# A change to a kernel

A Trainium2 kernel in raw Bass. Each change is traced through the code before it is run; then its result is given, and at the end why.

## The inputs

From the reference program:

~~~python
D_MODEL = 1024
BATCH = 1
SEQ = 256
DEPTH = 2
REL_BUCKETS = 32
REL_MAX_EXACT = 16
REL_MAX_DIST = 128
ATTN_HEADS = 8
GLA_HEADS = 4
GLA_DK = 64
GLA_DV = 128
GLA_RANK = 16
GLA_TAU = 16.0
GLA_CHUNK = 64
SWA_HEADS = ATTN_HEADS
SWA_KV_HEADS = 2
SWA_DH = 64
SWA_WINDOW = 128
MOBA_HEADS = ATTN_HEADS
MOBA_KV_HEADS = 2
MOBA_DH = 128
MOBA_BLOCK = 256
MOBA_TOPK = 3
MOBA_Q_CHUNK = 32
EPS = 1e-6
A_WIDTH = GLA_HEADS * GLA_DV
B_WIDTH = SWA_HEADS * SWA_DH
C_WIDTH = MOBA_HEADS * MOBA_DH
EVEN_WIDTH = A_WIDTH + B_WIDTH
EVEN_SPLITS = (GLA_HEADS * GLA_DK, GLA_HEADS * GLA_DK, A_WIDTH, GLA_RANK, A_WIDTH,
               B_WIDTH, SWA_KV_HEADS * SWA_DH, SWA_KV_HEADS * SWA_DH, B_WIDTH)
EVEN_COLS = 2832
ODD_SPLITS = (C_WIDTH, MOBA_KV_HEADS * MOBA_DH, MOBA_KV_HEADS * MOBA_DH, C_WIDTH)
ODD_COLS = 2560
N_EVEN = (DEPTH + 1) // 2
N_ODD = DEPTH // 2
PLE_DIM = 256
N_EVEN_2 = (DEPTH + 1) // 2
N_ODD_2 = DEPTH // 2
DA_HEADS = 4
DA_HEAD_DIM = 64
ROPE_THETA = 500000.0
def setup_inputs(seed=0):
    out = dict(first_inputs(seed))
    for name, value in second_inputs(seed + 1).items():
        if name != "x":
            out[name + "_2"] = value
    for name, value in third_inputs(seed + 2).items():
        if name != "x":
            out[name + "_3"] = value
    return out
def setup_inputs(seed=0):
    import zlib
    import numpy as np
    out = dict(_drawn_inputs(seed))
    spreads = {}
    factors = {'c_ln_b_2': 2.748,
     'attn_norm_g_3': 2.7,
     'mla_q_norm_g_3': 8.0,
     'mla_kv_norm_g_3': 8.0,
     'ffn_norm_g_3': 4.087,
     'final_norm_g_3': 2.979}
    for name, (base, spread) in spreads.items():
        noise = np.random.default_rng([zlib.crc32(name.encode()), seed]).standard_normal(out[name].shape)
        drawn = base * np.exp(spread * noise) if base else spread * noise
        out[name] = jnp.asarray(drawn.astype(out[name].dtype))
    for name, factor in factors.items():
        out[name] = (out[name] * factor).astype(out[name].dtype)
    return out
~~~

## The kernel

This version passes the check below. Parts that the changes do not touch are left out, as marked.

~~~python
import concourse.bass as bass
from concourse import mybir
F32 = mybir.dt.float32
F32R = mybir.dt.float32r
I32 = mybir.dt.int32
U32 = mybir.dt.uint32
ALU = mybir.AluOpType
ACT = mybir.ActivationFunctionType
AX_X = mybir.AxisListType.X
ENG = mybir.EngineType
ds = bass.ds
P = 128
# ... lines 13 to 75 left out
    def next(self, sem, by=1):
        self.passed[sem.num] = self.passed.get(sem.num, 0) + by
        return sem, self.passed[sem.num]
# ... lines 79 to 97 left out
SIGNALS = (
    "added angled angles_made bias_loaded bias_made centred chosen_made cleared conv_high conv_low "
# ... lines 100 to 137 left out
        self.ps = nc.alloc_psum_tensor("ps", [P, 8, 512], F32)
# ... lines 139 to 202 left out
def split_low(V, k, flow, c, i=0, halves=(0, 1)):
# ... lines 204 to 209 left out
def wait_split(T, flow, c, i=0):
# ... lines 211 to 215 left out
    T.e.matmul(out, x[0], w[0], start=start, stop=False, **more)
    T.e.matmul(out, x[0], w[1], start=False, stop=False, **more)
    return T.e.matmul(out, x[1], w[0], start=False, stop=stop, **more)
def high_times(T, out, x, w, start, **more):
    T.e.matmul(out, x[0], w[0], start=start, stop=False, **more)
    T.e.matmul(out, x[0], w[1], start=False, stop=False, **more)
def low_times(T, out, x, w, stop, **more):
    return T.e.matmul(out, x[1], w[0], start=False, stop=stop, **more)
def wait_high(T, k, short=0):
    T.e.wait_ge(k.s["parts_high"], T.passed[k.s["parts_low"].num] - short)
def wait_low(T, k, short=0):
# ... lines 227 to 230 left out
def split_low_next(V, k, c, halves=(0, 1)):
# ... lines 232 to 236 left out
def turn_pe(T, k, src, tiles, k_tiles, freed="parts_low", at=0):
# ... lines 238 to 242 left out
        for n, kt in enumerate(ks):
# ... lines 244 to 259 left out
        for n, kt in enumerate(ks):
# ... lines 261 to 264 left out
def turn_dve(V, k, tiles, k_tiles, dst, gain=None, at=0, k0=0):
# ... lines 266 to 269 left out
        for n, kt in enumerate(ks):
# ... lines 271 to 278 left out
def newton(V, k, out, var, scratch, done=None):
# ... lines 280 to 303 left out
        kt = 2 * b + n
# ... lines 305 to 307 left out
def turn_pair(T, k, b, turned="turned"):
    turn_columns(T, k, b, 0)
    T.tell(turn_columns(T, k, b, 1), k.s[turned])
def turn_first(T, k, turned="turned"):
    turn_pair(T, k, 0, turned)
    turn_pair(T, k, 1, turned)
def turn_last(T, k, t, turned="turned"):
# ... lines 315 to 319 left out
    turn_dve(V, k, TWO, 4, k.xT, gain, at=4)
def turn_last_dve(V, k, gain):
    turn_dve(V, k, TWO, 4, tuple(part[:, 4:8, :] for part in k.xT), gain, at=6, k0=4)
def first_products(T, k, sem, bank):
# ... lines 324 to 329 left out
    def high_products(t, kts):
        for kt in kts:
            high_times(*terms(t, kt), t == 0 and kt == 0, skip_group_check=True)
    def low_products(t, kts):
        for kt in kts:
# ... lines 335 to 365 left out
def first_chunk_pe(T, k):
    T.tell(first_products(T, k, k.s["added"], 0), k.main.used)
# ... lines 368 to 444 left out
def scale_twice_dve(V, k, ahead=None):
# ... lines 446 to 489 left out
def meta_products_pe(T, k, c, kts):
    for kt in kts:
# ... lines 492 to 497 left out
def meta_sum_dve(V, k, n, mat, width=CW):
# ... lines 499 to 503 left out
    for kt in range(KT):
# ... lines 505 to 528 left out
        self.bank, self.turned = k.ps[:, 4 + par, :], k.ps[:, 6 + par, 0:2 * P]
# ... lines 530 to 547 left out
def dense_pe(T, k, u):
# ... lines 549 to 551 left out
    sem, parts = k.s["added"], k.s["parts_low"]
    def products(f, c, m, kts):
        for kt in kts:
# ... lines 555 to 558 left out
    def high_products(m, kts):
        for kt in kts:
# ... lines 561 to 563 left out
    def low_products(m, kts):
        for kt in kts:
# ... lines 566 to 639 left out
        T.tell(sums(1, t, 0, c, stop=True), k.s["ffn_made"])
    sums(0, 0, 1, c)
    T.tell(sums(1, 0, 1, c, stop=True), k.s["ffn_made"])
# ... lines 643 to 653 left out
def skip_split_low(V, k, flow, c, i=0):
# ... lines 655 to 735 left out
def heads_made(T, k):
    for name in ("heads_v", "heads_a"):
        if T.passed.get(k.s[name].num):
            T.e.wait_ge(k.s[name], T.passed[k.s[name].num])
def two_heads(src, base, dh, dst):
    rows = dst.shape[0]
    return [([(src(t)[:, base + (h + u) * dh:base + (h + u + 1) * dh], P) for u in range(2) for t in range(NT)],
# ... lines 743 to 754 left out
class Jobs:
    def __init__(self, T, k, jobs, banks):
        self.jobs, self.banks = jobs, banks
        self.base = {name: T.passed.get(k.s[name].num, 0) for name in ("heads_v", "heads_a")}
        for n in range(len(jobs)):
            T.next(k.s["heads_a" if n % 2 else "heads_v"])
    def pe(self, T, k, part):
        nb = len(self.banks)
        for n in part:
            sources, _ = self.jobs[n]
            if n >= nb:
                name = "heads_a" if (n - nb) % 2 else "heads_v"
                T.e.wait_ge(k.s[name], self.base[name] + (n - nb) // 2 + 1)
# ... lines 768 to 773 left out
def heads_made_first(T, k, jobs, n):
    T.e.wait_ge(k.s["heads_v"], jobs.base["heads_v"] + (n + 1) // 2)
    if n > 1:
        T.e.wait_ge(k.s["heads_a"], jobs.base["heads_a"] + n // 2)
# ... lines 778 to 780 left out
def jobs_act(A, k, jobs, banks, part):
    for n in part:
        turned = A.next(k.s["heads_turned"])
        if n % 2:
            A.e.wait_ge(*turned)
            A.tell(A.e.copy(*job_copy(k, banks, n, jobs[n])), k.s["heads_a"])
def jobs_dve(V, k, jobs, banks, part):
    for n in part:
        turned = V.next(k.s["heads_turned"])
        if n % 2 == 0:
            V.e.wait_ge(*turned)
            V.tell(V.e.tensor_copy(*job_copy(k, banks, n, jobs[n])), k.s["heads_v"])
def head_pairs(src, base, dst):
    return [([(src(t)[:, base + (p + u) * P:base + (p + u + 1) * P], P) for u in range(2) for t in range(NT)],
# ... lines 795 to 831 left out
        bank, at = self.outs[h % 2]
# ... lines 833 to 845 left out
    bank, at = a.prob[h % 2]
# ... lines 847 to 921 left out
    bank, at = a.prob[h % 2]
# ... lines 923 to 953 left out
def scale_pair_dve(V, k, a, s):
    p = (s - 3) // 2
    if s < 3 or s % 2 == 0:
        return
    V.e.wait_ge(*V.next(k.s["inverse_out"]))
    V.tell(V.e.tensor_tensor(a.pair_rows(p), a.pair_out(k, p), a.pair_rows(p), ALU.mult),
           k.s["pair_scaled"])
# ... lines 961 to 1075 left out
def chunk_pe(T, k, m, tiles, after=None, within=None, bank=None):
# ... lines 1077 to 1080 left out
        evac = T.next(k.s["evac"])
# ... lines 1082 to 1089 left out
        for kt in range(KT if t < NT else 0):
# ... lines 1091 to 1110 left out
def half_pe(T, k, n, part, fresh=False):
    c, t, bank = T.chunk, n % NT, n % 3
    high, low = k.xT
    if part == 0:
        wait_split(T, k.main, c)
        if n >= 3:
            T.e.wait_ge(*T.next(k.s["added"]))
# ... lines 1118 to 1123 left out
        for kt in pair:
            high_times(*terms(kt), kt == 0)
        wait_low(T, k, 1 - part)
        for kt in pair:
            ins = low_times(*terms(kt), kt == 3)
    else:
        for kt in pair:
# ... lines 1131 to 1135 left out
    if n == 7 and part == 1:
        T.next(k.s["added"], 3)
def half_dve(V, k, n, banks=None):
    t, cols = n % NT, slice(512 * (n // 2 % 2), 512 * (n // 2 % 2 + 1))
    if t == 0:
        V.e.wait_ge(*V.next(k.s["half_made"]))
    else:
        V.e.wait_ge(k.main.used, V.chunk + 1)
        V.chunk += 1
    V.tell(V.e.tensor_tensor(k.h[:, t, cols], k.h[:, t, cols], k.ps[:, n % 3 if banks is None else banks[n], :],
                             ALU.add), k.s["added"])
def last_halves_pe(T, k, router=False, fresh=True):
    added = k.s["added"]
    for n in (4, 5, 6):
        for part in range(2):
            half_pe(T, k, n, part, fresh and n == 4)
    T.e.wait_ge(added, T.passed[added.num] + 2)
# ... lines 1153 to 1157 left out
    for part in range(2):
        half_pe(T, k, 7, part)
def last_halves_dve(V, k, c, gain, banks=None):
    half_dve(V, k, 4, banks)
    half_dve(V, k, 5, banks)
    split_low_next(V, k, c)
    half_dve(V, k, 6, banks)
    turn_first_dve(V, k, gain)
    half_dve(V, k, 7, banks)
# ... lines 1167 to 1189 left out
class Even:
    def __init__(self, k):
# ... lines 1192 to 1205 left out
        self.jobs = head_pairs(lambda t: self.qe[:, t, :], 0, self.qeT) + \
# ... lines 1207 to 1227 left out
EVEN_BANKS, SWA_BANKS = (2, 3), (5, 2)
# ... lines 1229 to 1236 left out
    evac = T.next(k.s["evac"])
# ... lines 1238 to 1243 left out
        for kt in range(4 * half, 4 * half + 4):
# ... lines 1245 to 1263 left out
    V.e.scalar_tensor_tensor(gate, gate, 1.0, got, ALU.add, ALU.mult).then_inc(k.s["evac"], 1)
# ... lines 1265 to 1268 left out
    for kt in range(KT):
# ... lines 1270 to 1286 left out
def gla_scores_pe(T, k, g):
    heads_made(T, k)
# ... lines 1289 to 1318 left out
def even_pe(T, k):
# ... lines 1320 to 1334 left out
    def after4(t):
        if t == 0:
            T.e.wait_ge(*T.next(k.s["ke_made"]))
            Jobs(T, k, g.jobs, EVEN_BANKS).pe(T, k, range(2))
# ... lines 1339 to 1348 left out
    jobs = Jobs(T, k, g.swa_jobs, SWA_BANKS)
    def after7(j):
        if j == 1:
            T.e.wait_ge(*T.next(k.s["copied"]))
            T.e.wait_ge(k.s["evac"], T.passed[k.s["evac"].num] + 1)
            jobs.pe(T, k, range(2))
        if j == 3:
            heads_made_first(T, k, jobs, 2)
            step_pe(T, k, a, 0)
    gate_chunk_pe(T, k, 7, after7)
    def after8(j):
        if j == 0:
            jobs.pe(T, k, range(2, 3))
# ... lines 1362 to 1364 left out
    heads_made(T, k)
# ... lines 1366 to 1381 left out
def even_act(A, k):
# ... lines 1383 to 1412 left out
    jobs_act(A, k, g.jobs, EVEN_BANKS, range(2))
# ... lines 1414 to 1453 left out
def even_dve(V, k):
    g, ps, s = Even(k), k.ps, k.s
    a = g.swa(k)
    evac = V.passed.get(s["evac"].num, 0)
# ... lines 1458 to 1481 left out
    jobs_dve(V, k, g.jobs, EVEN_BANKS, range(2))
# ... lines 1483 to 1530 left out
    V.chunk = 11
# ... lines 1532 to 1548 left out
    turn_dve(V, k, TWO, 4, k.xT, at=1)
# ... lines 1550 to 1558 left out
    half_dve(V, k, 0)
    split_low_next(V, k, 13)
    half_dve(V, k, 1)
    turn_dve(V, k, TWO, 4, tuple(part[:, 4:8, :] for part in k.xT), at=5)
    half_dve(V, k, 2)
    split_low_next(V, k, 14)
    half_dve(V, k, 3)
    split_low_next(V, k, 15)
    last_halves_dve(V, k, 16, "norm1")
class Odd:
    def __init__(self, k):
        self.pr = pr = k.tokens(0, 2560)
        self.qT, self.kT = k.area(3072, 8, SEQ), k.area(5120, 2, SEQ)
        self.jobs = two_heads(lambda t: pr[:, t, :], 1024, P, self.kT) + \
# ... lines 1573 to 1581 left out
def odd_pe(T, k):
    o = Odd(k)
    a = o.steps(k)
    jobs = Jobs(T, k, o.jobs, (2,))
# ... lines 1586 to 1589 left out
    def after6(t):
        if t == 0:
            T.e.wait_ge(k.s["evac"], k_evac)
            jobs.pe(T, k, range(1))
    chunk_pe(T, k, 6, TWO, after6)
    def turn_heads(m):
        T.e.wait_ge(k.s["evac"], k_evac + m - 5)
        jobs.pe(T, k, range(m - 6, m - 5))
    def after(m, t):
        if t == 0:
            if m == 7:
                T.e.wait_ge(*T.next(k.s["bias_loaded"], 32))
            heads_made_first(T, k, jobs, m - 5)
# ... lines 1603 to 1606 left out
        chunk_pe(T, k, m, TWO, lambda t, m=m: after(m, t), lambda m=m: turn_heads(m))
    T.e.wait_ge(*T.next(k.s["evac"], 2))
    jobs.pe(T, k, range(4, 5))
    T.e.wait_ge(k.s["outed"], T.passed[k.s["outed"].num] + 1)
    turn_pe(T, k, k.mix_tile, TWO, 4)
    heads_made(T, k)
# ... lines 1613 to 1628 left out
def odd_act(A, k):
# ... lines 1630 to 1642 left out
    jobs_act(A, k, o.jobs, (2,), range(1))
    evac_act(A, k, o.pr, 6, r=r)
    for m in (7, 8, 9):
        split_high_next(A, k, c0 + m + 2, (0,))
        jobs_act(A, k, o.jobs, (2,), range(m - 6, m - 5))
# ... lines 1648 to 1653 left out
    jobs_act(A, k, o.jobs, (2,), range(4, 5))
# ... lines 1655 to 1668 left out
def odd_dve(V, k):
    o = Odd(k)
    a = o.steps(k)
    c0, evac = V.chunk, V.passed[k.s["evac"].num]
# ... lines 1673 to 1677 left out
    jobs_dve(V, k, o.jobs, (2,), range(1))
    V.e.wait_ge(*V.next(k.s["bias_loaded"], 32))
    for m in (7, 8, 9):
        jobs_dve(V, k, o.jobs, (2,), range(m - 6, m - 5))
        for part in range(2):
# ... lines 1683 to 1687 left out
    jobs_dve(V, k, o.jobs, (2,), range(4, 5))
    turn_dve(V, k, TWO, 4, k.xT)
    V.chunk = c0 + 10
    for s in (6, 7, 8, 9):
# ... lines 1692 to 1695 left out
        if s == 8:
            half_dve(V, k, 0)
            split_low_next(V, k, c0 + 13)
            half_dve(V, k, 1)
    half_dve(V, k, 2)
    turn_dve(V, k, TWO, 4, tuple(part[:, 4:8, :] for part in k.xT), at=3)
    half_dve(V, k, 3)
# ... lines 1703 to 1710 left out
def block1_act(A, k):
# ... lines 1712 to 1715 left out
    deferred_act(A, k, "norm1", k.s["added"], 6, 8)
# ... lines 1717 to 1719 left out
    deferred_act(A, k, "first", k.s["added"], 6, 8, twice=True)
# ... lines 1721 to 1739 left out
    ang, turns, part = (k.wide[:, 1, at:at + 16].rearrange("p (t f) -> p t f", t=NT) for at in (832, 880, 896))
# ... lines 1741 to 1807 left out
class Mixer:
    def __init__(self, k):
        self.pr = pr = k.tokens(0, 3072)
        self.qT, self.kT = k.area(0, 4, SEQ), k.area(1024, 4, SEQ)
        self.both = k.area(4096, NT, 4, 256).rearrange("p t h (c e) -> p t h c e", c=2)
        self.jobs = head_pairs(lambda t: pr[:, t, :], 0, self.qT) + head_pairs(lambda t: pr[:, t, :], 512, self.kT)
# ... lines 1814 to 1825 left out
MIXER_BANKS = (3, 4, 5, 6)
# ... lines 1827 to 1839 left out
def mixer_pe(T, k):
# ... lines 1841 to 1844 left out
        chunk_pe(T, k, n, TWO, bank=2 if n == 2 else None)
    jobs = Jobs(T, k, m.jobs, MIXER_BANKS)
    def after4(t):
        if t == 1:
            T.e.wait_ge(*T.next(k.s["qk_roped"]))
            jobs.pe(T, k, range(4))
    chunk_pe(T, k, 4, TWO, after4)
    def after5(t):
        if t == 0:
            heads_made(T, k)
# ... lines 1855 to 1858 left out
        chunk_pe(T, k, n, TWO, lambda t, n=n: step_pe(T, k, a, 2 * (n - 5) + t))
# ... lines 1860 to 1866 left out
    turn_pe(T, k, k.mix_tile, TWO, 4, at=5)
# ... lines 1868 to 1870 left out
        for part in range(2):
            half_pe(T, k, n, part, n == 0)
    T.e.wait_ge(*T.next(k.s["conv_low"]))
    last_halves_pe(T, k, fresh=False)
def mixer_act(A, k):
# ... lines 1876 to 1887 left out
    jobs_act(A, k, m.jobs, MIXER_BANKS, range(4))
# ... lines 1889 to 1910 left out
def mixer_dve(V, k):
# ... lines 1912 to 1916 left out
    c0, evac = V.chunk, V.passed[k.s["evac"].num]
# ... lines 1918 to 1930 left out
    jobs_dve(V, k, m.jobs, MIXER_BANKS, range(4))
# ... lines 1932 to 1956 left out
    turn_dve(V, k, TWO, 4, k.xT, at=5)
# ... lines 1958 to 1965 left out
    V.chunk = c0 + 12
    half_dve(V, k, 0)
# ... lines 1968 to 1971 left out
    half_dve(V, k, 1)
    split_low_next(V, k, c0 + 15)
    half_dve(V, k, 2)
    half_dve(V, k, 3)
# ... lines 1976 to 1988 left out
        for kt in range(KT):
# ... lines 1990 to 2033 left out
def ple_act(A, k, gain, twice=False):
# ... lines 2035 to 2060 left out
    added = A.passed.get(k.s["prod_out"].num, 0)
    A.e.wait_ge(k.s["prod_out"], added + 2)
# ... lines 2063 to 2078 left out
    c0, evac = V.chunk, V.passed[k.s["evac"].num]
# ... lines 2080 to 2100 left out
    turn_dve(V, k, TWO, 2, pT, at=2)
# ... lines 2102 to 2112 left out
    V.chunk = c0 + 5
# ... lines 2114 to 2140 left out
        for part in range(2):
# ... lines 2142 to 2145 left out
    last_halves_pe(T, k, router=True)
# ... lines 2147 to 2186 left out
def spatial_dve(V, k):
# ... lines 2188 to 2190 left out
    c0, evac = V.chunk, V.passed[k.s["evac"].num]
# ... lines 2192 to 2229 left out
    turn_dve(V, k, TWO, 4, k.xT, at=2)
# ... lines 2231 to 2234 left out
    half_dve(V, k, 0)
    turn_dve(V, k, TWO, 4, tuple(part[:, 4:8, :] for part in k.xT), at=4)
    meta_parts_dve(V, k)
    for n in range(1, 4):
        half_dve(V, k, n)
        if n in (1, 3):
            split_low_next(V, k, c0 + 11 + n // 2)
    for n in (4, 5):
        half_dve(V, k, n)
    split_low_next(V, k, c0 + 13)
    half_dve(V, k, 6)
    router_operand_dve(V, k, 0)
    half_dve(V, k, 7)
# ... lines 2248 to 2268 left out
        kt = 4 * half + n
# ... lines 2270 to 2276 left out
        kt = 4 * half + 2 + n
# ... lines 2278 to 2280 left out
def route_pe(T, k):
    r, ps, s = Route(k), k.ps, k.s
    def scores(kts):
        for t in range(NT):
            for kt in kts:
# ... lines 2286 to 2288 left out
    T.e.wait_ge(s["added"], T.passed[s["added"].num] - 1)
    turn_last(T, k, 0, "heads_turned")
    T.e.wait_ge(s["added"], T.passed[s["added"].num])
# ... lines 2292 to 2306 left out
def route_act(A, k):
# ... lines 2308 to 2310 left out
    A.e.wait_ge(s["added"], A.passed[s["added"].num] + 6)
# ... lines 2312 to 2314 left out
    A.e.wait_ge(*A.next(s["added"], 8))
# ... lines 2316 to 2326 left out
    r, ps, s, sm = Route(k), k.ps, k.s, k.small
# ... lines 2328 to 2417 left out
    return tuple(by_half(part, half) for part in slot_tokens(k, e % 2))
# ... lines 2419 to 2424 left out
def moe_pe(T, k, flow, c0, u0, read=None):
    m, ps, kept = Moe(k), k.ps, (NEXP - 1 if T.again else 0)
    ident = k.const("ident")
    def gather(bank, n):
        for kt in range(4 * n, 4 * n + 4):
# ... lines 2430 to 2442 left out
        for kt in range(4 * n, 4 * n + 4):
# ... lines 2444 to 2501 left out
        before = Round(k, c0, u0, g.n - 1, g.i)
# ... lines 2503 to 2545 left out
    m, ps, more = Moe(k), k.ps, None
    def high(u, bank, n):
        A.e.wait_ge(*A.next(flow.product))
        for kt in range(4 * n, 4 * n + 4):
# ... lines 2550 to 2611 left out
def moe_dve(V, k, flow, c0, u0, gates, place, read=None):
    m, ps, more = Moe(k), k.ps, None
# ... lines 2614 to 2623 left out
        for kt in range(4 * n, 4 * n + 4):
# ... lines 2625 to 2766 left out
def block2_act(A, k):
    mixer_act(A, k)
    load_p_act(A, k, 0)
    deferred_act(A, k, "ffn0", k.s["added"], 6, 8)
    dense_act(A, k, 0)
    deferred_act(A, k, "ple0", k.s["ffn_added"], 2, 4)
    ple_act(A, k, "mix1")
    spatial_act(A, k)
    route_act(A, k)
    load_p_act(A, k, 1)
    more = moe_act(A, k, k.main, A.chunk, 1, lambda: overflow(k, ENG.Activation))
    A.chunk += MOE_CHUNKS
    return more
def block2_dve(V, k):
    mixer_dve(V, k)
    scale_h_dve(V, k)
    dense_dve(V, k, 0)
    dense_out_dve(V, k, 0, 0)
    dense_out_dve(V, k, 1, 0)
    dense_out_dve(V, k, 0, 1)
    turn_first_dve(V, k, "ple0")
    dense_out_dve(V, k, 1, 1)
    turn_last_dve(V, k, "ple0")
    scale_h_dve(V, k)
    ple_dve(V, k, "mix1")
    scale_h_dve(V, k)
    spatial_dve(V, k)
    route_dve(V, k)
    r = Route(k)
    more = moe_dve(V, k, k.main, V.chunk, 1, r.gates, r.place, lambda: overflow(k, ENG.DVE))
    V.chunk += MOE_CHUNKS
    return more
class Third:
    def __init__(self, k):
        w = k.work
        self.pr = pr = k.tokens(0, 2560)
        self.prm = prm = k.proj[0:META, 5120:6368]
        self.meta_rows = k.proj[:, 5120:6368]
        self.meta_values = self.meta_rows[:, 736:1248]
        self.blocks = [(0, META), (META, P), (META + P, P)]
        self.keys = (META + P, KEYS3)
        self.causal = k.const("causal3")
        self.scratch = k.mix[:, :, :].rearrange("p t d -> p (t d)")
        flat = k.wide[:, :, :].rearrange("p t d -> p (t d)")
        self.score, self.keep, self.left = (flat[:, n * 544:n * 544 + sum(self.keys)] for n in range(3))
        self.relu = [self.left, self.keep]
        self.inverse = flat[:, 1536:1792].rearrange("p (t c) -> p t c", t=NT)
        self.inverse_spread = (flat[:, 1792:2048], k.area(8448, SEQ))
        self.wi = k.small[:, 176:192].rearrange("p (t h) -> p t h", t=NT)
        self.best = k.small[:, 160:176].rearrange("p (t e) -> p t e", t=NT)
        self.qiT = k.proj[:, 6880:7904].rearrange("p (h s) -> p h s", h=4)
        self.kiT = k.proj[:, 7904:8176]
        self.index_jobs = head_pairs(lambda t: pr[:, t, :], 512, self.qiT)
        self.cqT = tuple(part[:, 0:512].rearrange("p (k s) -> p k s", k=2) for part in k.smallT)
        self.ckvT = tuple(part[:, 0:KEYS3].rearrange("p (k s) -> p k s", k=1) for part in k.smallT)
        self.kv, self.q = k.area(0, 3, D), k.area(7296, NT, 768)
        self.qT, self.kT = k.area(3072, 8, SEQ), k.area(5120, 8, KEYS3)
        self.mla_jobs = two_heads(lambda t: self.q[:, t, :], 0, 96, self.qT[0:96]) + [
            key_columns(self.kT[0:64, h, :], lambda t, h=h: self.kv[:, t, h * P:h * P + 64]) for h in range(8)]
        self.qsT, self.ksT = self.qiT, k.area(7296, 4, KEYS3)
        self.dsa_jobs = head_pairs(lambda t: pr[:, t, :], 1536, self.qsT) + [
            self.keys_job(self.ksT[:, p, :], 1024 + p * P, 224 + p * P, P) for p in range(4)]
    def keys_job(self, dst, lo, mlo, width):
        return [(self.meta_rows[:, mlo:mlo + width], META)] + [(self.pr[:, t, lo:lo + width], P) for t in range(NT)], dst
    def mla(self, k):
        tile_of = (NT, 0, 1)
        return Steps(
            8, self.keys, lambda h, t: self.qT[0:96, h, t * P:(t + 1) * P], lambda h: self.kT[0:96, h, :],
            lambda h, b: self.kv[:, tile_of[b], h * P + 64:(h + 1) * P], self.blocks,
            96 ** -0.5, lambda h: self.causal, None, 64, (3, 4), ((5, 0), (6, 0)), MLA_OUTS, 7, turned=k.mixT,
            inverse=(self.inverse, self.inverse_spread))
    def dsa(self, k):
        def values(h, b):
            if b == 0:
                return self.meta_values[:, h * 64:(h + 1) * 64]
            return self.pr[:, b - 1, 2048 + h * 64:2048 + (h + 1) * 64]
        def rows(h):
            return slice(64 * (h % 2), 64 * (h % 2 + 1))
        return Steps(
            8, self.keys, lambda h, t: self.qsT[rows(h), h // 2, t * P:(t + 1) * P],
            lambda h: self.ksT[rows(h), h // 2, :], values, self.blocks, 64 ** -0.5, lambda h: self.keep,
# ... lines 2848 to 2854 stand in the diff
    cos, sin = (k.const(f"{name}{half}").rearrange("p (t f) -> p t f", t=NT + 1)[0:rows, t0:t0 + tiles]
                .unsqueeze(2).to_broadcast([rows, tiles, heads, half]) for name in ("cos", "sin"))
    rope(X, x[:, :, :, off:off + half], x[:, :, :, off + half:off + 2 * half], cos, sin, scratch)
def evac3_act(A, k, b3, m, mat=None, width=CW):
    A.e.wait_ge(k.main.used, A.chunk + 1)
    for t in range(NT):
        ins = A.e.activation(b3.pr[:, t, m * CW:(m + 1) * CW], k.ps[:, m % 2, t * CW:(t + 1) * CW], ACT.Copy,
                             scale=scale_of(k)[:, t:t + 1])
    A.tell(ins, k.s["evac"])
    if mat is not None:
        A.tell(A.e.copy(b3.prm[:, mat:mat + width], k.ps[2 * META:3 * META, 2, 0:width]), k.s["meta_wide"])
    A.chunk += 1
def index_pe(T, k, b3, heads):
    for h in heads:
        if h >= 3:
            T.e.wait_ge(*T.next(k.s["relu_made"]))
        half = slice(64 * (h % 2), 64 * (h % 2 + 1))
        at = 0
        for t in range(NT):
            ins = T.e.matmul(k.ps[:, INDEX_BANKS[h % 3], at:at + b3.keys[t]], b3.qiT[half, h // 2, t * P:(t + 1) * P],
                             b3.kiT[half, 0:b3.keys[t]], start=True, stop=True)
            at += b3.keys[t]
        T.tell(ins, k.s["idx_made"])
def index_act(A, k, b3, heads):
    for h in heads:
        A.e.wait_ge(*A.next(k.s["idx_made"]))
        if h >= 2:
            A.e.wait_ge(*A.next(k.s["idx_added"]))
        A.tell(A.e.activation(b3.relu[h % 2], k.ps[:, INDEX_BANKS[h % 3], 0:sum(b3.keys)], ACT.Relu,
                              scale=64 ** -0.5), k.s["relu_made"])
def index_dve(V, k, b3, heads):
    for h in heads:
        V.e.wait_ge(*V.next(k.s["relu_made"]))
        if h:
            V.e.wait_ge(*V.told(k.s["idx_added"]))
        at = 0
        for t in range(NT):
            cols = slice(at, at + b3.keys[t])
            if h:
                ins = V.e.scalar_tensor_tensor(b3.score[:, cols], b3.relu[h % 2][:, cols], b3.wi[:, t, h:h + 1],
                                               b3.score[:, cols], ALU.mult, ALU.add)
            else:
                ins = V.e.tensor_scalar(b3.score[:, cols], b3.relu[0][:, cols], b3.wi[:, t, 0:1], None, ALU.mult)
            at += b3.keys[t]
        V.tell(ins, k.s["idx_added"])
def choose_dve(V, k, b3, s):
    at = (0, b3.keys[0])
    if s == 0:
        V.join()
        V.e.wait_ge(*V.told(k.s["idx_added"]))
        V.step(V.e.tensor_tensor(b3.left, b3.score, b3.causal, ALU.add))
    if s < 8:
        V.join()
        for t in range(NT):
            V.step(V.e.max(b3.best[:, t, :], b3.left[:, at[t]:at[t] + b3.keys[t]]))
        for t in range(NT):
            left = b3.left[:, at[t]:at[t] + b3.keys[t]]
            V.join()
            V.step(V.e.match_replace(left, b3.best[:, t, :], left, TAKEN))
    if s == 8:
        V.join()
        V.step(V.e.tensor_scalar(b3.keep, b3.left, TAKEN, None, ALU.is_equal))
        V.join()
        V.step(V.e.tensor_scalar(b3.keep, b3.keep, -NEG, NEG, ALU.mult, ALU.add))
        V.join()
        V.step(V.e.tensor_tensor(b3.keep, b3.keep, b3.causal, ALU.add))
def small_hn(k):
    scratch = k.mix[:, :, :].rearrange("p t d -> p (t d)")
    return [scratch[:, n * P:(n + 1) * P] for n in range(3)] + [scratch[:, 384:640], scratch[:, 640:896]]
def small_sources(b3):
    return [b3.pr[:, 0, 0:P], b3.pr[:, 1, 0:P], b3.prm[:, 0:P], b3.pr[:, 0, 256:512], b3.pr[:, 1, 256:512]]
def small_norm_act(A, k, b3):
    ss, r = k.small[:, 12:17], k.small[:, 20:25]
    preload(A, k, ACT.Sqrt)
    A.e.wait_ge(*A.told(k.s["evac"]))
    A.e.wait_ge(k.s["meta_sum"], 1)
    A.e.wait_ge(*A.next(k.s["ones_set"]))
    at = SCR
    for n, x in enumerate(small_sources(b3)):
        rows, width = x.shape
        ins = A.e.activation(k.work[0:rows, at:at + width], x, ACT.Square, accum_out=ss[0:rows, n:n + 1])
        at += width
    A.tell(ins, k.s["squared"])
    A.e.wait_ge(*A.next(k.s["var_made"]))
    A.tell(A.e.activation(r, ss, ACT.Sqrt), k.s["root"])
def small_norm_dve(V, k, b3):
    ss, r, tmp = k.small[:, 12:17], k.small[:, 20:25], k.small[:, 28:33]
    V.tell(V.e.memset(ss, 1.0), k.s["ones_set"])
    V.e.wait_ge(*V.next(k.s["squared"]))
    V.e.tensor_scalar(ss[:, 0:3], ss[:, 0:3], 1.0 / P, 1e-6, ALU.mult, ALU.add)
    V.tell(V.e.tensor_scalar(ss[:, 3:5], ss[:, 3:5], 1.0 / 256, 1e-6, ALU.mult, ALU.add), k.s["var_made"])
    newton(V, k, r, ss, tmp)
    V.join()
    for n, (x, hn) in enumerate(zip(small_sources(b3), small_hn(k))):
        rows = x.shape[0]
        ins = V.e.tensor_scalar(hn[0:rows, :], x, r[0:rows, n:n + 1], None, ALU.mult)
    V.tell(ins, k.s["normed"])
def ukv_pe(T, k, b3):
    c = T.chunk
    wait_split(T, k.main, c)
    for n in range(4):
        for t in range(NT):
            x = tuple(part[:, 0, t * P:(t + 1) * P] for part in b3.ckvT)
            ins = times(T, k.ps[:, 3 + n, t * CW:(t + 1) * CW], x, weights(k, c, n * CW, CW), True, True)
        T.tell(ins, k.s["small_made"])
    T.e.wait_ge(k.s["evac"], T.passed[k.s["evac"].num] + 2)
    T.e.wait_ge(k.s["meta_sum"], 2)
    for n in range(2):
        x = tuple(part[:, 0, 2 * P:KEYS3] for part in b3.ckvT)
        ins = times(T, meta_kv(k, n), x, weights(k, c, n * 512, 512), True, True)
    T.tell(ins, k.main.used)
    T.chunk += 1
def meta_kv(k, n):
    return k.ps[0:META, (7, 2)[n], :]
def uq_pe(T, k, b3, part):
    c = T.chunk
    wait_split(T, k.main, c)
    def terms(n, t, kt):
        x = tuple(part[:, kt, t * P:(t + 1) * P] for part in b3.cqT)
        return T, k.ps[:, 3 + n, t * CW:(t + 1) * CW], x, weights(k, c, kt * 768 + n * CW, CW)
    for n in part:
        if n == 0:
            wait_high(T, k)
            for t in range(NT):
                for kt in range(2):
                    high_times(*terms(n, t, kt), t == 0 and kt == 0, skip_group_check=True)
            wait_low(T, k)
        for t in range(NT):
            for kt in range(2):
                if n == 0:
                    ins = low_times(*terms(n, t, kt), kt == 1, skip_group_check=True)
                else:
                    ins = times(*terms(n, t, kt), kt == 0, kt == 1)
        T.tell(ins, k.main.used if n == 2 else k.s["small_made"])
# ... lines 2989 to 3002 stand in the diff
            T.e.wait_ge(k.s["parts_high"], base + n + kt + 1)
        high_times(*terms, kt == 0)
# ... lines 3005 to 3026 stand in the diff
    def products(t, rows, kts):
        out = k.ps[0:rows, 1, t * CW:(t + 1) * CW]
        for kt in kts:
            x = (high[:, kt, t * P:t * P + rows], low[:, kt, t * P:t * P + rows])
            ins = times(T, out, x, weights(k, c, kt * CW, CW), kt == 0, kt == KT - 1)
        return ins
    wait_split(T, k.main, c)
    T.e.wait_ge(*T.next(evac))
    T.e.wait_ge(k.s["pair_scaled"], 2)
    products(0, P, range(KT))
    T.e.wait_ge(k.s["masked_l"], T.passed[k.s["masked_l"].num] + 2)
    pair_step_pe(T, k, mla, 7)
    T.tell(products(1, P, range(KT)), k.s["values_made"])
    pair_step_pe(T, k, mla, 8)
    T.e.wait_ge(k.s["masked_l"], T.passed[k.s["masked_l"].num] + len(mla.score))
    T.e.wait_ge(*T.next(k.s["pool_roped"]))
    T.e.wait_ge(k.s["pair_scaled"], 3)
# ... lines 3044 to 3057 stand in the diff
    b3 = Third(k)
    first_pairs_pe(T, k, THREE)
    chunk_pe(T, k, 1, TWO)
    chunk_pe(T, k, 2, TWO)
    chunk_pe(T, k, 3, TWO)
    T.e.wait_ge(*T.next(k.s["normed"]))
    hn = small_hn(k)
    turn_pe(T, k, lambda t, rows: hn[t][0:rows, :], THREE, 1, at=3)
    chunk_pe(T, k, 4, THREE)
    parts_made(T, k)
    ukv_pe(T, k, b3)
    turn_pe(T, k, lambda t, rows: hn[3 + t], TWO, 2, at=1)
    T.e.wait_ge(*T.next(k.s["small_out"], 4))
    T.e.wait_ge(*T.next(k.s["index_roped"]))
    T.e.wait_ge(*T.next(k.s["pool_roped"]))
    index = Jobs(T, k, b3.index_jobs, INDEX_JOB_BANKS)
    index.pe(T, k, range(2))
    uq_pe(T, k, b3, range(1))
    heads_made(T, k)
    at = 0
    for rows, src in ((META, b3.meta_rows[:, 160:224]), (P, b3.pr[:, 0, 160:224]), (P, b3.pr[:, 1, 160:224])):
        ins = T.e.transpose(k.ps[0:64, INDEX_JOB_BANKS[0], at:at + P], src, k.const("ident"))
        at += rows
    T.tell(ins, k.s["ki_turned"])
    T.e.wait_ge(*T.next(k.s["small_out"]))
    uq_pe(T, k, b3, range(1, 3))
    T.e.wait_ge(*T.next(k.s["ki_copied"]))
    index_pe(T, k, b3, range(4))
    mla_jobs = Jobs(T, k, b3.mla_jobs, MLA_BANKS)
    def after5(t):
        if t == 0:
            index_pe(T, k, b3, range(4, 8))
            T.next(k.s["relu_made"], 3)
        if t == 1:
            T.e.wait_ge(*T.next(k.s["mla_roped"]))
            T.e.wait_ge(k.s["small_out"], T.passed[k.s["small_out"].num])
            mla_jobs.pe(T, k, range(6))
        if t == 2:
            mla_jobs.pe(T, k, range(6, 12))
            T.e.wait_ge(k.s["relu_made"], T.passed[k.s["relu_made"].num])
            at = 0
            for rows, src in ((META, b3.meta_rows[:, 128:160]), (P, b3.pr[:, 0, 128:160]), (P, b3.pr[:, 1, 128:160])):
                ins = T.e.transpose(k.ps[0:32, 6, at:at + P], src, k.const("ident"))
                at += rows
            T.tell(ins, k.s["kr_turned"])
    chunk_pe(T, k, 5, THREE, after5)
    mla, dsa, base = b3.mla(k), b3.dsa(k), T.passed[k.s["parts_low"].num]
    def after6(t):
        if t == 0:
            heads_made(T, k)
            T.e.wait_ge(*T.next(k.s["kr_copied"]))
        pair_step_pe(T, k, mla, t)
    chunk_pe(T, k, 6, TWO, after6)
    def after7(t):
        if t == 1:
            T.e.wait_ge(k.s["meta_sum"], T.passed[k.s["meta_sum"].num] + 1)
        pair_step_pe(T, k, mla, 2 + t)
    chunk_pe(T, k, 7, TWO, after7)
    def after8(t):
        if t == 1:
            T.e.wait_ge(k.s["evac"], T.passed[k.s["evac"].num] + 1)
        pair_step_pe(T, k, mla, 4 + t)
    chunk_pe(T, k, 8, THREE, after8)
# ... lines 3121 to 3132 stand in the diff
def block3_act(A, k):
    b3 = Third(k)
    c0 = A.chunk
    split_high_next(A, k, c0 + 3)
    scaled(A, k)
    A.e.wait_ge(*A.next(k.s["meta_cleared"]))
    evac3_act(A, k, b3, 0, 0, 224)
    evac3_act(A, k, b3, 1)
    small_norm_act(A, k, b3)
    split_high_next(A, k, c0 + 4)
    evac3_act(A, k, b3, 2)
    split_high_next(A, k, c0 + 5)
    evac3_act(A, k, b3, 3)
    turn_act(A, k, THREE, 1, b3.ckvT[0], "kv3", at=3)
    split_high_next(A, k, c0 + 6)
    evac3_act(A, k, b3, 4, 224)
    split_high_next(A, k, c0 + 7)
    for n in range(4):
        cols = slice(n * CW, (n + 1) * CW)
        A.e.wait_ge(*A.next(k.s["small_made"]))
        A.tell(A.e.copy(b3.kv[:, 0:NT, cols], k.ps[:, 3 + n, :].rearrange("p (t w) -> p t w", t=NT)), k.s["small_out"])
    turn_act(A, k, TWO, 2, b3.cqT[0], "q3", at=1)
    jobs_act(A, k, b3.index_jobs, INDEX_JOB_BANKS, range(2))
    A.e.wait_ge(k.main.used, A.chunk + 1)
    for n in range(2):
        ins = A.e.copy(b3.kv[0:META, NT, n * 512:(n + 1) * 512], meta_kv(k, n))
    A.tell(ins, k.s["small_out"])
    A.chunk += 1
    split_high_next(A, k, c0 + 8)
    for n in range(3):
        cols = slice(n * CW, (n + 1) * CW)
        wait_product(A, k, n, 3, k.s["small_made"])
        A.tell(A.e.copy(b3.q[:, :, cols], k.ps[:, 3 + n, :].rearrange("p (t w) -> p t w", t=NT)), k.s["small_out"])
    A.chunk += 1
    index_act(A, k, b3, range(4))
    split_high_next(A, k, c0 + 9)
    index_act(A, k, b3, range(4, 8))
    A.next(k.s["idx_added"], 2)
    preload(A, k, ACT.Exp)
    jobs_act(A, k, b3.mla_jobs, MLA_BANKS, range(12))
    A.e.wait_ge(*A.next(k.s["kr_turned"]))
    A.tell(A.e.copy(b3.kT[64:96, :, :], k.ps[0:32, 6, 0:KEYS3].unsqueeze(1).to_broadcast([32, 8, KEYS3])),
           k.s["kr_copied"])
    evac3_act(A, k, b3, 5, 480)
    mla, dsa = b3.mla(k), b3.dsa(k)
    def step(s):
        inverse_act(A, k, mla, s)
        exp_act(A, k, mla, s)
        spread_act(A, k, mla, s)
        pair_act(A, k, mla, s)
    split_high_next(A, k, c0 + 10, (0,))
    step(0)
    split_high_next(A, k, c0 + 10, (1,))
    step(1)
    evac3_act(A, k, b3, 6)
    split_high_next(A, k, c0 + 11, (0,))
    step(2)
    split_high_next(A, k, c0 + 11, (1,))
    step(3)
    evac3_act(A, k, b3, 7)
    split_high_next(A, k, c0 + 12, (0,))
    step(4)
    split_high_next(A, k, c0 + 12, (1,))
    step(5)
    step(6)
    evac3_act(A, k, b3, 8, 736)
    split_high_next(A, k, c0 + 13, (0,))
    step(7)
    split_high_next(A, k, c0 + 13, (1,))
    A.e.wait_ge(*A.next(k.s["values_made"]))
    for t in range(NT):
        ins = A.e.activation(b3.pr[:, t, 9 * CW:10 * CW], k.ps[:, 1, t * CW:(t + 1) * CW], ACT.Copy,
                             scale=scale_of(k)[:, t:t + 1])
    A.tell(ins, k.s["values_out"])
    step(8)
    inverse_act(A, k, mla, 9)
    jobs_act(A, k, b3.dsa_jobs, DSA_BANKS, range(6))
    exp_act(A, k, dsa, 0)
    pair_act(A, k, mla, 10)
    A.e.wait_ge(k.main.used, A.chunk + 1)
    A.tell(A.e.copy(b3.prm[:, 992:992 + CW], k.ps[2 * META:3 * META, 2, 0:CW]), k.s["meta_wide"])
    A.chunk += 1
    exp_act(A, k, dsa, 1)
    spread_act(A, k, dsa, 1)
    for n in range(4):
        for part in range(2):
            if n % 2 == 1:
                split_high_next(A, k, c0 + 14 + n // 2, (part,))
            inverse_act(A, k, dsa, 2 + 2 * n + part)
            spread_act(A, k, dsa, 2 + 2 * n + part)
            exp_act(A, k, dsa, 2 + 2 * n + part)
            pair_act(A, k, dsa, 2 + 2 * n + part)
    pair_act(A, k, dsa, 10)
    A.chunk += 2
    split_high_next(A, k, c0 + 16)
    split_high_next(A, k, c0 + 17)
    A.chunk += 2
    load_row_act(A, k, "final3")
    deferred_act(A, k, "ffn3", k.s["added"], 6, 8)
    dense_act(A, k, last_layer(A))
    A.e.wait_ge(*A.next(k.s["ffn_added"], 2))
    A.step(square_act(A, k, 0))
    preload(A, k, ACT.Sqrt)
    A.e.wait_ge(*A.next(k.s["ffn_added"], 2))
    A.join()
    A.tell(square_act(A, k, 1), k.s["squared"])
    root_act(A, k, scale_of(k))
    out = k.out.rearrange("b (t p) d -> p (b t) d", p=P)
    gained = gained_of(k)
    scaled(A, k)
    A.step(A.e.activation(k.h[:, 1, :], gained[:, 1, :], ACT.Copy, scale=scale_of(k)[:, 1:2]))
    A.join()
    A.e.dma_start(out[:, 1, :], k.h[:, 1, :]).then_inc(k.s["out_stored"], 16)
def block3_dve(V, k):
    b3 = Third(k)
    c0 = V.chunk
    evac = V.passed[k.s["evac"].num]
    V.next(k.s["evac"], N_IN3)
    split_low_next(V, k, c0 + 3)
    meta_sum_dve(V, k, 0, 0, 224)
    V.e.wait_ge(k.s["evac"], evac + 2)
    small_norm_dve(V, k, b3)
    V.e.tensor_scalar(b3.wi, b3.pr[:, :, 224:232], 8 ** -0.5, None, ALU.mult)
    split_low_next(V, k, c0 + 4)
    split_low_next(V, k, c0 + 5)
    turn_dve(V, k, THREE, 1, b3.ckvT, "kv3", at=3)
    V.e.wait_ge(k.s["evac"], evac + 4)
    rope3(V, k, b3.pr[:, :, 512:1024], 8, 32, 0, b3.scratch[:, 1024:2048])
    V.join()
    V.tell(V.e.memset(k.small[0:1, 222:223], 0.0), k.s["index_roped"])
    split_low_next(V, k, c0 + 6)
    meta_sum_dve(V, k, 1, 224)
    split_low_next(V, k, c0 + 7)
    turn_dve(V, k, TWO, 2, b3.cqT, "q3", at=1)
    jobs_dve(V, k, b3.index_jobs, INDEX_JOB_BANKS, range(2))
    V.e.wait_ge(*V.next(k.s["ki_turned"]))
    for half in range(2):
        ins = V.e.tensor_copy(b3.kiT[64 * half:64 * (half + 1), :], k.ps[0:64, INDEX_JOB_BANKS[0], 0:KEYS3])
    V.tell(ins, k.s["ki_copied"])
    split_low_next(V, k, c0 + 8)
    V.e.wait_ge(*V.next(k.s["small_out"], 8))
    rope3(V, k, b3.q, 8, 16, 0, b3.scratch[:, 1024:2048], step=96, off=64)
    V.join()
    V.tell(V.e.memset(k.small[0:1, 222:223], 0.0), k.s["mla_roped"])
    index_dve(V, k, b3, range(4))
    split_low_next(V, k, c0 + 9)
    index_dve(V, k, b3, range(4, 8))
    jobs_dve(V, k, b3.mla_jobs, MLA_BANKS, range(12))
    mla, dsa = b3.mla(k), b3.dsa(k)
    for s in range(10):
        mask_dve(V, k, mla, s)
        invert_dve(V, k, mla, s)
        if s in (0, 7):
            meta_sum_dve(V, k, 2 + s // 7, 480 + 256 * (s // 7))
# ... lines 3287 to 3296 stand in the diff
    mask_dve(V, k, dsa, 0)
    mask_dve(V, k, dsa, 1)
    meta_sum_dve(V, k, 4, 992)
    pair_dve(V, k, mla, 10)
    for n in range(4):
        for part in range(2):
            mask_dve(V, k, dsa, 2 + 2 * n + part)
            invert_dve(V, k, dsa, 2 + 2 * n + part)
            if n % 2 == 1:
                split_low_next(V, k, c0 + 14 + n // 2, (part,))
            if part == 0 and n >= 1:
# ... lines 3308 to 3315 stand in the diff
    dense_dve(V, k, last_layer(V))
    gained = gained_of(k)
    V.e.wait_ge(*V.next(k.s["final_loaded"], 16))
    for half in range(2):
        cols = slice(half * 512, (half + 1) * 512)
        for t in range(NT):
            dense_out_dve(V, k, t, half)
        V.e.wait_ge(*V.told(k.s["ffn_added"]))
        for t in range(NT):
            V.step(V.e.tensor_tensor(gained[:, t, cols], k.h[:, t, cols], k.wide[:, 0, cols], ALU.mult))
    r = scale_h_dve(V, k)
    V.e.wait_ge(*V.told(k.s["scaled"]))
    V.tell(V.e.tensor_scalar(k.h[:, 0, :], gained[:, 0, :], r[:, 0:1], None, ALU.mult), k.s["final_done"])
def gathers_pool(G, k, turn):
    m, flow, r, first = Moe(k), k.main, Route(k), 1 - turn
    product = turn * MOE_PRODUCTS
    def store(e):
        G.e.wait_ge(flow.kept, turn * (NEXP - 1) + e + 1)
        G.e.dma_start(k.expert_rows[e * SLOTS:(e + 1) * SLOTS, :], m.out(e)).then_inc(k.s["expert_stored"], 16)
    G.e.wait_ge(k.s["scattered"], 16 * 2 * NT)
    for e in range(first, NEXP):
        if e >= 4:
            store(e - 4)
        if e >= first + 2:
            G.e.wait_ge(flow.product, product + 2 + 2 * (e - 2))
        elif not turn:
            G.e.wait_ge(flow.product, 2)
            if e == first + 1:
                G.e.wait_ge(flow.used, k.moe_at + 3 * 6)
        at = e * SEQ + turn * SLOTS
        G.e.dma_start(k.mix[:, e % 2, :], k.slot_rows[at:at + SLOTS, :]).then_inc(k.rows_gathered[e % 2], 16)
    for e in range(NEXP - 4, SUMMED[0]):
        store(e)
    G.e.wait_ge(k.s["expert_stored"], (turn + 1) * 16 * SUMMED[0])
    G.e.wait_ge(*G.next(k.s["ranked"]))
    for n in range(2 * NT):
        G.e.wait_ge(flow.used, k.moe_at + turn * (AHEAD + MOE_CHUNKS) + 3 * (FG * SUMMED[0] + 3 + 2 * n))
        G.e.indirect_dma_start(m.ranked(*divmod(n, NT)), None, k.expert_rows,
                               bass.IndirectOffsetOnAxis(ap=r.row_index[:, n:n + 1], axis=0)).then_inc(
                                   k.s["rank_rows"], 16)
def clear_rows_pool(G, k):
    zero = k.mix[:, 1, :]
    G.e.wait_ge(k.s["ffn_added"], 1)
    G.step(G.e.memset(zero, 0.0))
    G.join()
    for e in range(2 * NEXP):
        G.e.dma_start(k.slot_rows[e * SLOTS:(e + 1) * SLOTS, :], zero).then_inc(k.s["zero_stored"], 16)
    G.e.dma_start(k.expert_rows[SUMMED[0] * SLOTS:SUMMED[0] * SLOTS + 1, :], zero[0:1, :]).then_inc(
        k.s["zero_stored"], 16)
def scatter_pool(G, k):
    r = Route(k)
    G.e.wait_ge(k.s["zero_stored"], 16 * (2 * NEXP + 1))
    G.e.wait_ge(k.s["normed"], 2)
    G.e.wait_ge(k.s["placed"], 1)
    for n in range(2 * NT):
        G.e.indirect_dma_start(k.slot_rows, bass.IndirectOffsetOnAxis(ap=r.slot_index[:, n:n + 1], axis=0),
                               k.mix[:, n % NT, :], None).then_inc(k.s["scattered"], 16)
def experts_pool(G, k):
    scatter_pool(G, k)
    G.e.wait_ge(*G.next(k.s["routed"]))
    more = overflow(k, ENG.Pool)
    gathers_pool(G, k, 0)
    with k.nc.If(more > 0):
        G.e.wait_ge(k.main.moe_added, 4)
        gathers_pool(G, k, 1)
def block3_pool(G, k):
    b3 = Third(k)
    scratch = k.proj[:, 6368:6880]
    evac = N_IN1 + N_ODD + N_IN2 + N_OUT + N_CIN + N_OUT
    meta = b3.prm.unsqueeze(1)
    G.e.wait_ge(k.s["experts_left"], 1)
    G.step(G.e.memset(b3.meta_rows, 0.0))
    G.step(G.e.memset(b3.kv[:, NT, :], 0.0))
    G.tell(G.e.memset(k.probM[:, :, :, :], 0.0), k.s["meta_cleared"])
    G.e.wait_ge(k.s["evac"], evac + 1)
    rope3(G, k, b3.pr[:, :, 160:224], 1, 32, 0, scratch)
    G.join()
    G.e.wait_ge(k.s["meta_sum"], 1)
    rope3(G, k, meta[:, :, 160:224], 1, 32, NT, scratch)
    G.join()
# ... lines 3396 to 3413 left out
    T = Prog(k.nc.tensor, None)
# ... lines 3415 to 3438 left out
    V = Prog(k.nc.vector, k.steps["dve"])
# ... lines 3440 to 3459 left out
    sp, part = k.nc.sync, k.moe_at + MOE_CHUNKS + AHEAD
# ... lines 3461 to 3636 left out
~~~

## The check

Each version is built for the chip and then run in the instruction-level simulator with its race detector on. The run must end, and the outputs must be finite and agree with the reference within bounds. A version can fail by a data race, a semaphore race, a deadlock, NaN or inf, wrong values, a read of memory that it has not written, or a refusal by the build. The simulator fills memory that was never written with NaN and refuses most reads of bytes that still belong to an earlier tile.

## Change 1, to the kernel above

~~~diff
--- before.py
+++ after.py
@@ -2848,7 +2848,7 @@
             None, 64, (3, 4), ((5, 0), (6, 0)), DSA_OUTS, 7, paired=True, turned=tuple(part[:, 4:8, 0:SEQ] for part in k.xT),
             inverse=(self.inverse, self.inverse_spread))
 MLA_OUTS, DSA_OUTS, HALF3_BANKS = (2, 1, 3, 2), (2, 2, 2, 2), (0, 1, 0, 1, 0, 1, 2, 0)
-JOB_BANKS, INDEX_JOB_BANKS, INDEX_BANKS, MLA_BANKS, DSA_BANKS = (3, 4, 5), (0, 6), (6, 7, 0), (3, 4, 5), (3, 4)
+JOB_BANKS, INDEX_JOB_BANKS, INDEX_BANKS, MLA_BANKS, DSA_BANKS = (3, 4, 5), (0, 6), (6, 7, 0), (3, 4, 5), (3, 4, 0)
 def rope3(X, k, x, heads, half, t0, scratch, step=None, off=0):
     rows, tiles, step = x.shape[0], x.shape[1], step or 2 * half
     x = x.rearrange("p t (h d) -> p t h d", d=step)
@@ -2989,14 +2989,14 @@
     if 2 in part:
         T.chunk += 1
         T.next(k.s["small_out"], 3)
-def half3_pe(T, k, n, part, base):
+def half3_pe(T, k, n, kts, base):
     c, t, bank = T.chunk, n % NT, HALF3_BANKS[n]
     parts = k.mixT if n < 4 else tuple(half[:, 4:8, :] for half in k.xT)
-    if part == 0:
+    if 0 in kts:
         wait_split(T, k.main, c)
         if n >= 2 and n != 6:
             T.e.wait_ge(*T.next(k.s["added"]))
-    for kt in range(2 * part, 2 * part + 2):
+    for kt in kts:
         terms = (T, k.ps[:, bank, :], tuple(half[:, kt, t * P:(t + 1) * P] for half in parts),
                  weights(k, c, kt * 512, 512))
         if n % 4 == 0:
@@ -3005,22 +3005,22 @@
         if n % 4 == 0:
             T.e.wait_ge(k.s["parts_low"], base + n + kt + 1)
         ins = low_times(*terms, kt == 3)
-    if part == 1:
+    if 3 in kts:
         T.tell(ins, k.s["half_made"] if t == 0 else k.main.used)
         if t == NT - 1:
             T.chunk += 1
-    if n == 7 and part == 1:
-        T.next(k.s["added"], 3)
+        if n == 7:
+            T.next(k.s["added"], 3)
 def last_halves3_pe(T, k, base):
     added = k.s["added"]
-    for n in (4, 5, 6):
-        for part in range(2):
-            half3_pe(T, k, n, part, base)
+    for kts in (range(3), range(3, 4)):
+        for n in (4, 5):
+            half3_pe(T, k, n, kts, base)
+    half3_pe(T, k, 6, range(4), base)
     T.e.wait_ge(added, T.passed[added.num] + 2)
     turn_first(T, k)
     T.next(k.s["parts_low"], 2)
-    for part in range(2):
-        half3_pe(T, k, 7, part, base)
+    half3_pe(T, k, 7, range(4), base)
 def between_pe(T, k, b3, mla, dsa):
     c, evac = T.chunk, k.s["evac"]
     high, low = k.xT
@@ -3044,14 +3044,15 @@
     jobs = Jobs(T, k, b3.dsa_jobs, DSA_BANKS)
     jobs.pe(T, k, range(2))
     pair_step_pe(T, k, mla, 9)
+    T.e.wait_ge(*T.next(evac))
     jobs.pe(T, k, range(2, 6))
-    heads_made(T, k)
+    heads_made_first(T, k, jobs, 3)
     pair_step_pe(T, k, dsa, 0)
-    T.e.wait_ge(*T.next(evac))
     T.e.wait_ge(*T.next(k.s["meta_sum"]))
     T.e.wait_ge(k.s["pair_scaled"], 4)
     T.tell(meta_products_pe(T, k, c, range(KT)), k.main.used)
     pair_step_pe(T, k, dsa, 1)
+    heads_made(T, k)
     T.e.wait_ge(*T.next(k.s["values_out"]))
     T.chunk += 1
 def block3_pe(T, k):
@@ -3121,12 +3122,10 @@
     between_pe(T, k, b3, mla, dsa)
     for n in range(4):
         for part in range(2):
-            if (n, part) != (3, 1):
-                half3_pe(T, k, n, part, base)
+            half3_pe(T, k, n, range(2 * part, 2 * part + 2), base)
             if (n, part) == (0, 0):
                 T.e.wait_ge(*T.next(k.s["meta_sum"]))
             pair_step_pe(T, k, dsa, 2 + 2 * n + part)
-    half3_pe(T, k, 3, 1, base)
     T.next(k.s["parts_low"], 8)
     last_halves3_pe(T, k, base)
     dense_pe(T, k, last_layer(T))
@@ -3287,10 +3286,12 @@
         if s in (0, 1, 2, 3, 4, 5, 7, 8):
             n = s if s < 6 else s - 1
             split_low_next(V, k, c0 + 10 + n // 2, (n % 2,))
+        if s < 9:
+            scale_pair_dve(V, k, mla, s)
         choose_dve(V, k, b3, s)
         if s == 9:
             jobs_dve(V, k, b3.dsa_jobs, DSA_BANKS, range(6))
-        scale_pair_dve(V, k, mla, s)
+            scale_pair_dve(V, k, mla, s)
         pair_dve(V, k, mla, s)
     V.chunk = c0 + 12
     V.join()
@@ -3308,8 +3309,8 @@
                 half_dve(V, k, n - 1, HALF3_BANKS)
             scale_pair_dve(V, k, dsa, 2 + 2 * n + part)
             pair_dve(V, k, dsa, 2 + 2 * n + part)
+    half_dve(V, k, 3, HALF3_BANKS)
     pair_dve(V, k, dsa, 10)
-    half_dve(V, k, 3, HALF3_BANKS)
     split_low_next(V, k, c0 + 16)
     last_halves_dve(V, k, c0 + 17, "ffn3", HALF3_BANKS)
     scale_h_dve(V, k)
~~~

### Trace

1. Hunks in diff order.
 - `DSA_BANKS` goes from (3, 4) to (3, 4, 0): PSUM banks used by the six `dsa_jobs`.
 - `half3_pe` takes `kts` instead of `part`; semaphores `added`, `half_made`, `main.used`, `parts_high`, `parts_low`.
 - `last_halves3_pe` issues kt 0..2 of n=4 and n=5, then kt 3 of both, then n=6 and n=7 whole; banks 0, 1, 2, 0.
 - `between_pe`: the second `evac` wait moves ahead of jobs 2..5; `heads_made` before dsa step 0 becomes `heads_made_first(T, k, jobs, 3)`; the full `heads_made` comes after dsa step 1.
 - `block3_pe`: half (3, 1) is issued before pair step 9.
 - `block3_dve`: for s < 9 `scale_pair_dve` runs before `choose_dve`.
 - `block3_dve`: `half_dve(3)` runs before `pair_dve(10)`.

2. Job banks. With nb=3 the jobs take 0→3, 1→4, 2→0, 3→3, 4→4, 5→0, provided `job_copy` indexes cyclically as `pe` does; its body is left out. Even jobs are copied by VectorE (`heads_v`), odd ones by ScalarE (`heads_a`). The reuse wait is `name = "heads_a" if (n - nb) % 2 else "heads_v"` with value base + (n-nb)//2 + 1. Job 3 waits for heads_v base+1, which is job 0 (bank 3). Job 4 waits for heads_a base+1, which is job 1 (bank 4). Job 5 waits for heads_v base+2, which is job 2 (bank 0). Reuse among the jobs themselves is ordered.

3. Is bank 0 free at job 2? Chunk 8 accumulates there, and `evac3_act(A, k, b3, 8, 736)` reads `k.ps[:, m % 2, ...]`, bank 0. In `between_pe` the first `T.next(evac)` stands before products into bank 1 and so is chunk 7's. The moved second one is chunk 8's and now precedes `jobs.pe(T, k, range(2, 6))`. ScalarE issues evac 8 before step 7, so no cycle forms. The next user of bank 0 is half n=0, and the full `heads_made` after dsa step 1 waits for jobs 2 and 5 before it. Bank 0 closes.

4. Are the operands of dsa steps 0 and 1 made? `dsa_jobs` is the query pairs followed by four key jobs. Six jobs in all means two query jobs (pairs 0-1, then 2-3) and keys p=0..3 as jobs 2..5. Heads 0 and 1 read `qsT[..., 0, ...]` (job 0) and `ksT[..., 0, :]` (job 2). `heads_made_first(…, 3)` waits heads_v base + (3+1)//2 = base+2, hence jobs 0 and 2, and heads_a base + 3//2 = base+1, hence job 1. The operands are covered.

5. Is the destination of dsa step 0 free? The dsa `Steps` has `(3, 4)` in the place where mla has it too. That this is the score pair fits `T.e.wait_ge(k.s["masked_l"], T.passed[...] + len(mla.score))`, which guards the hand-over to jobs in banks 3 and 4. The other bank arguments are probabilities in 5 and 6, outputs in `DSA_OUTS` bank 2, and 7 for the meta rows. So the scores of head 0 go to bank 3 and of head 1 to bank 4. The last job in bank 3 is now job 3, copied by ScalarE; its completion is heads_a base+2.

6. Which PE waits precede dsa step 0 and imply heads_a base+2? Job 3: heads_v 1. Job 4: heads_a 1. Job 5: heads_v 2. `heads_made_first`: heads_v 2, heads_a 1, both already met. The waits of `meta_sum` and `pair_scaled` 4 stand after step 0, and evac 8 is earlier on ScalarE than the jobs. VectorE's copies of jobs 0 and 2 wait only for `heads_turned` counts, never for ScalarE's copy of job 3. Nothing printed orders the copy of job 3 out of bank 3 before the score matmul into bank 3. A transposed key tile covers 272 columns (META 16 plus 256), and head 0's scores cover 416 in the same bank, so bytes overlap as well. The body of `pair_step_pe` is left out; a masked wait inside it could only speak of mla scores, already masked before the jobs were written.

7. Could queue order save it? TensorE's own order puts the transpose of job 3 before the matmul, but says nothing of ScalarE's read. The Trainium skill's page "PSUM — Partial Sum Buffer" says that engines touching one bank and quadrant need a semaphore between them, since the chip neither arbitrates nor stalls. In the old version the full `heads_made` before step 0 supplied it. Here the finding stands: an unordered read and write of bank 3.

8. Bank 4 at dsa step 1: job 4 is copied by VectorE as heads_v base+3. PE waits `pair_scaled` 4 before the meta products. VectorE issues `scale_pair_dve(V, k, mla, s)` at s=9 after `jobs_dve(... range(6))`, and that queue is strict FIFO in the skill's account, with a pipeline flush between ops. Bank 4 is at least indirectly ordered; it does not help bank 3.

9. `half3_pe` by kts. For n=0..3 the ranges are 0..1 and 2..3, as before. For n=4, kts 0..2 waits `added` once and parts base+5..base+7; n=5 then waits `added` again and reads the same kt 0..2. Then n=4 kt 3 waits base+8, stops and raises `half_made`; n=5 kt 3 raises `used` and advances the chunk. `c = T.chunk` is the same in all four calls. Banks 0 and 1 are distinct, so two open groups do not clear each other's written bits. n=6 begins on the next chunk in bank 2. The `added` count: n=2, 3, 4, 5 give four, then the +2 wait gives 6, n=7 takes one, and 3 more gives 8, matching eight `half_dve` calls. This hunk closes.

10. Half (3, 1) before pair step 9: its parts were waited for by n=0 and its bank 1 is waited for at part 0. VectorE's `half_dve(3)` waits for `main.used`, raised by (3, 1), and no longer sits behind `pair_dve(10)`. n=5 needs that addition, n=4 kt 3 needs `pair_dve(10)`; both come on VectorE without waiting for them. No cycle.

11. The moved `scale_pair_dve` acts at s=3, 5, 7 and, unmoved, at s=9 after the jobs. It waits for `inverse_out` of work whose mask and inversion VectorE already issued; `choose_dve` touches `score`, `left`, `keep` and `best` only. The pair_scaled order stays 1..4. No fault seen.

12. Ranking: bank arithmetic, counters and reordered halves hold. The early dsa step 0 writes bank 3 while ScalarE may still read job 3 from it, and no semaphore closes that. The detector should report this as a data race before any value is compared; the residual doubt is the unseen body of `pair_step_pe`.

Verdict before the run: it fails with a data race (chance of passing: 10 in 100).

### Result

The version failed with a data race.

~~~text
PsumBankConflict: PSUM bank conflict (core 0): Activation READ(ps) and the earlier PE WRITE(ps) both use PSUM bank 3, partitions 0-31, and nothing orders them: the earlier instruction is PE instruction #8970 and engine Activation is only synchronized with PE instructions through #8961.
Prior Instruction I-7828 :  PE Matmult out=[dt.float32@ps_set+1680:[[4096, 128], [1, 272]]] in=[dt.float32@work_set+7296:[[9216, 64], [1, 272]], dt.float32@proj_set+7008:[[8192, 64], [1, 128]]] start_tensor_calc=True stop_tensor_calc=True tile_size=(64, 128) tile_position=(0, 0)  update:S[scored]++1
Current Instruction I-15570 : ACT TensorCopy wait:S[heads_turned]>=36 out=[dt.float32@work_set+7568:[[9216, 128], [1, 272]]] in=[dt.float32@ps_set+1536:[[4096, 128], [1, 272]]]  update:S[heads_a]++1
~~~

## Trying a fix

Step 6 found it. The Activation copy to work_set+7568, adding to heads_a, is job 3's; PE #8970 writes head 0's second score tile at ps_set+1680, bank 3. `heads_made_first(T, k, jobs, 3)` stops at heads_a base+1; a count of 4 asks base+2, still leaving jobs 4 and 5 open.

~~~diff
--- before.py
+++ after.py
@@ -3047,5 +3047,5 @@
     T.e.wait_ge(*T.next(evac))
     jobs.pe(T, k, range(2, 6))
-    heads_made_first(T, k, jobs, 3)
+    heads_made_first(T, k, jobs, 4)
     pair_step_pe(T, k, dsa, 0)
     T.e.wait_ge(*T.next(k.s["meta_sum"]))
~~~

With 4 the waits are heads_v base+2 and heads_a base+2, so jobs 0 to 3 are out before dsa step 0. ScalarE copies job 3 after its transpose alone, so no cycle appears. Bank 4 stays covered: job 4's VectorE copy precedes the fourth `pair_scaled`, awaited before step 1. Bank 0 waits on the full `heads_made`. The remaining risk is a fault in the reordered halves or left-out bodies that this race hid. Chance of passing: 88 in 100.

The patched version failed with a data race.

~~~text
PsumBankConflict: PSUM bank conflict (core 0): PE WRITE(ps) and the earlier DVE READ(ps) both use PSUM bank 4, partitions 0-31, and nothing orders them: the earlier instruction is DVE instruction #1764 and engine PE is only synchronized with DVE instructions through #1763. Two engines may not access one 2048-byte PSUM bank within the same 32-partition quadrant at the same time, reads included and whether or not their bytes overlap (here partitions 0-127 on DVE and 0-127 on PE): the bank is one single-ported RAM per partition and the hardware does not arbitrate. On trn2 the NEFF runs to completion and NRT reports TRAINIUM_NC_ERROR_TYPE_PSUM_COLLISION (NRT_EXEC_COMPLETED_WITH_ERR, code 1004), a colliding read can return corrupted data and a colliding Activation or DVE write is mostly dropped; measured for every pairing of a PE write, an Activation read or write and a DVE read or write in one block, clean across quadrants and across banks. Order the two with a semaphore wait, or put them on different banks. (neuron-cc's scheduler fences such pairs, in a pass concourse does not run; Tile
~~~

### A second try, on top of the first

The first fault is gone, but the patch fell short by one job: the same shortened wait also left bank 4 open. `heads_made_first(T, k, jobs, 4)` stops at heads_v base+2, job 2's copy, likely DVE #1763; job 4's copy out of bank 4, heads_v base+3, is then DVE #1764. The `pair_scaled` wait for 4 would order it, yet PE's write escapes that wait, so it likely stands before it: the left-out `pair_step_pe` likely writes head 1's scores to bank 4 during dsa step 0. Step 8 placed that write in step 1. The repair must wait for job 4 before step 0. A count of 5 gives heads_v base+3 and heads_a base+2, covering jobs 0 to 4, thus banks 3 and 4, and leaves job 5 in bank 0 to the later `heads_made`.

~~~diff
--- before.py
+++ after.py
@@ -3047,5 +3047,5 @@
     T.e.wait_ge(*T.next(evac))
     jobs.pe(T, k, range(2, 6))
-    heads_made_first(T, k, jobs, 4)
+    heads_made_first(T, k, jobs, 5)
     pair_step_pe(T, k, dsa, 0)
     T.e.wait_ge(*T.next(k.s["meta_sum"]))
~~~

Every copy out of banks 3 and 4 now precedes dsa step 0, whichever scores that step writes. Job 4's copy waits only on transposes already issued and on earlier VectorE work, which the original full `heads_made` also awaited, so no deadlock arises. Only job 5 stays open, in bank 0, next used by half n=0 after the full wait. A hidden fault in the reordered halves is the residual risk. Chance of passing: 90 in 100.

The patched version passed the check.

The run confirms that waiting for jobs 0 to 4 removes both conflicts; the patched version was not run on a chip. It cures the fault. Given up is the overlap of dsa step 0 with the copies of jobs 3 and 4; only job 5 stays deferred. "Bank 4 stays covered" was false, as the second run showed. That step 0 writes bank 4 is a guess at left-out lines which both runs fit. No run tested a hunk alone.

## Why change 1 failed

The rule, from the checker's message and the Trainium skill's page "PSUM — Partial Sum Buffer", is that two engines need an order between them per bank and quadrant, not per byte. Before the change the full `heads_made` stood before dsa step 0 and protected both score banks.

The narrowed wait was chosen by the operands of the step. It had to be chosen also by the last copy out of each bank that the step writes. With `DSA_BANKS` = (3, 4, 0) that is job 3 for bank 3, copied by ScalarE as `heads_a` base+2, and job 4 for bank 4, copied by VectorE as `heads_v` base+3.

The second fault follows the same rule. A wait protects only what is issued after it: `pair_scaled` 4 stands between dsa steps 0 and 1, so it orders nothing in step 0, which likely writes head 1's scores already.

A chip could be harmed (not run): the page describes `PSUM_COLLISION` with wrong reads, and the matmul that the first message names could overwrite columns 144 to 271 of bank 3 before the copy.

The trace in hindsight. The forecast was right, and step 6 decided it. The widths recount: 272 columns for the job, 144 + 272 = 416 for the scores.

Step 8 is false in its reassurance about bank 4: "it does not help bank 3" is true, but "at least indirectly ordered" rests on bank 4 being first written at dsa step 1, after the `pair_scaled` wait. The second run shows a write to bank 4 that no wait orders after a VectorE read; it likely belongs to step 0. Step 12 carries the slip on by naming bank 3 alone.

Step 11 is false in "`choose_dve` touches `score`, `left`, `keep` and `best` only": it also reads `b3.causal`, at s == 0 and s == 8.

Step 5 inferred score banks 3 and 4 from argument positions, and step 2 assumed cyclic use in `job_copy`, whose body is left out; the first message confirms bank 3 for both. The body of `pair_step_pe` was the doubt named in step 12, and it mattered in the other direction: it likely hid a further conflict, not a wait. The pass of the patched version clears the reordered halves, the moved `evac` wait and the moved `scale_pair_dve` together for the simulator.

To carry over. When a full wait is narrowed to the operands the next step reads, recount it also against each PSUM bank that step writes, including banks it may write ahead for a later step: after a change of bank rotation, a later job may still be waiting there for its copy on another engine.
